# Hybrid block: gated depthwise convolution, sliding-window attention and output projection

A Trainium2 kernel in Tile, and a series of changes to it. Each change is traced through the code, then its result is given.

The kernel handles the sequence in two sweeps of 1024 rows. `sweep` yields projection items whose `blocks` trace three matmuls per contraction step, on high and low parts of the operands. `Line.spend` advances a model clock by 0.6825 per block, and when a delayed chain falls due it traces the chain's next step between blocks; `attention(n)` is such a chain, with its scores and softmax first, then the transposes `tpp` and the `ga` load, then `ov`. The tensor engine runs in the traced order under `manual_schedule`, while work on the other engines may be reordered. Chains share two `tp` PSUM slots and one-slot SBUF tags: `ss` tiles cycle over four tags, `pt` and `qk` tiles over two each, and a tag's next tile waits until every access of the earlier one is finished.

## The inputs

The reference program's inputs, by name, type and shape:

~~~text
x: float32 [1, 2048, 1024]
norm_g: float32 [1, 1024]
w_in: float32 [1, 1024, 7680]
conv_dw_w: float32 [1, 31, 1024]
conv_dw_b: float32 [1, 1024]
conv_ln_g: float32 [1, 1024]
conv_ln_b: float32 [1, 1024]
w_conv_out: float32 [1, 1024, 1024]
attn_sinks: float32 [1, 16]
w_attn_out: float32 [1, 1024, 1024]
w_out: float32 [1, 1024, 1024]
final_norm_g: float32 [1024]
~~~

## The kernel

This version passes the check below.

~~~python
from collections import deque
from contextlib import ExitStack
from itertools import cycle
import numpy as np
import concourse.bass as bass
import concourse.tile as tile
from concourse import mybir
from concourse._compat import with_exitstack
from concourse.masks import make_identity
F32 = mybir.dt.float32
F32R = mybir.dt.float32r
I32 = mybir.dt.int32
AF = mybir.ActivationFunctionType
ALU = mybir.AluOpType
AX = mybir.AxisListType
P = 128
S = 2048
D = 1024
KC = D // P
T = 1024
NSWEEP = S // T
NB = T // P
TH = 512
TAPS = 31
HALO = TAPS - 1
HD = 64
NH = 16
NKV = 4
GQ = NH // NKV
C_GLU_A, C_GLU_B, C_CGATE, C_Q, C_K, C_V, C_AGATE, C_MC, C_MA = (
    0, 1024, 2048, 3072, 4096, 4352, 4608, 5632, 6656)
HH = HD // 2
E_Q, E_K = 3072 // P, 4096 // P
NR = TAPS + 4
EPS = 1e-5
NEG = -1e30
MM_US = 0.2275
LN_LAT = (14.0, 24.0)
LN_EVERY = 1.6
GLU_AFTER = (0, 6, 12, 16, 19, 22, 25, 28)
ROPE_EVERY = 3.2
CONV_EVERY = 2.4
ATT_EVERY = 13.8
LAT = (22.0, 16.0)
PRIO = 60
SCALE = HD ** -0.5
@with_exitstack
def hybrid_block(ctx: ExitStack, tc: tile.TileContext, x, par_d, w_in, w_conv, sinks, w_attn, w_out,
                 fin_g, rope_t, out):
    nc = tc.nc
    pe, act, dve, pool = nc.tensor, nc.scalar, nc.vector, nc.gpsimd
    const = ctx.enter_context(tc.tile_pool(name="const", bufs=1))
    slots = ctx.enter_context(tc.tile_pool(name="slots", bufs=1))
    stage = ctx.enter_context(tc.tile_pool(name="stage", bufs=4))
    work = ctx.enter_context(tc.tile_pool(name="work", bufs=2))
    mm_ps = ctx.enter_context(tc.tile_pool(name="mm_ps", bufs=4, space=bass.MemoryType.PSUM))
    tp_ps = ctx.enter_context(tc.tile_pool(name="tp_ps", bufs=2, space=bass.MemoryType.PSUM))
    cv_ps = ctx.enter_context(tc.tile_pool(name="cv_ps", bufs=1, space=bass.MemoryType.PSUM))
    dram = ctx.enter_context(tc.tile_pool(name="dram", bufs=1, space=bass.MemoryType.DRAM))
    x2, out2 = x[0], out[0]
    wout = w_out[0].rearrange("(k p) e -> p k e", p=P)
    def f(ap):
        return ap.bitcast(F32)
    H = [f"h{i}" for i in range(16)]
    A = [f"a{i}" for i in range(16)]
    C = [f"c{i}" for i in range(8)]
    WIDE = set(C) | {"a14"}
    def slot(tag, shape, dt, name):
        n = int(np.prod(shape[1:]))
        full = HALO + T + 2 if tag in WIDE else 1024
        t = slots.tile([P, full], dt, tag=tag, name=name)
        v = t[:, 0:n]
        if len(shape) == 3:
            v = v.rearrange("p (a b) -> p a b", b=shape[2])
        elif len(shape) == 4:
            v = v.rearrange("p (a b c) -> p a b c", b=shape[2], c=shape[3])
        return v
    def t2k(name, dt=F32):
        return work.tile([P, TH], dt, tag="t2k", name=name, bufs=5)
    rot = {}
    def next_of(key, tags):
        rot.setdefault(key, cycle(range(len(tags))))
        return tags[next(rot[key])]
    def load_first(half):
        xs = []
        for j in range(4):
            r0 = (4 * half + j) * P
            xs.append(slot(A[7 * half + j], [P, D], F32, f"xf{half}_{j}"))
            nc.sync.dma_start(out=xs[-1], in_=x2[r0:r0 + P, :])
        return xs
    x_first = load_first(0)
    ident_r = const.tile([P, P], F32R, name="ident_r")
    ident = f(ident_r)
    ident_0 = slot(A[4], [P, P], F32, "ident_0")
    make_identity(nc, ident_0)
    dve.tensor_copy(out=ident_r, in_=ident_0)
    ones_0 = slot(A[5], [P, P], F32, "ones_0")
    dve.memset(ones_0, 1.0 / D)
    ones = const.tile([P, P], F32R, name="ones")
    dve.tensor_copy(out=ones, in_=ones_0)
    causal = const.tile([P, P], F32, name="causal")
    dve.memset(causal, 1.0)
    pool.affine_select(out=causal, in_=causal, pattern=[[-1, P]], compare_op=ALU.is_ge, fill=0.0,
                       base=0, channel_multiplier=1)
    causal_i = causal.bitcast(I32).unsqueeze(1).broadcast_to([P, 2, P])
    eps = const.tile([P, 2], F32, name="eps_t")
    dve.memset(eps, EPS)
    act.activation(out=eps[:, 1:2], in_=eps[:, 0:1], func=AF.Sqrt)
    eps = eps[:, 0:1]
    sink_bc = const.tile([P, NH], F32, name="sink_bc")
    nsink = const.tile([P, NH], F32, name="nsink")
    nc.sync.dma_start(out=sink_bc, in_=sinks.partition_broadcast(P).rearrange("p o h -> p (o h)"))
    dve.tensor_scalar(out=nsink, in0=sink_bc, scalar1=-1.0, scalar2=None, op0=ALU.mult)
    par = const.tile([P, KC, NR], F32, name="par")
    nc.sync.dma_start(out=par, in_=par_d)
    def tap(c, j):
        return par[:, c, j:j + 1]
    g_norm = par[:, :, TAPS:TAPS + 1]
    def cbias(c):
        return par[:, c, TAPS + 1:TAPS + 2]
    def lng(c):
        return par[:, c, TAPS + 2:TAPS + 3]
    def lnb(c):
        return par[:, c, TAPS + 3:TAPS + 4]
    glu_halo = const.tile([P, KC, HALO], F32, name="glu_halo")
    dve.memset(glu_halo, 0.0)
    spill = {n: dram.tile([NSWEEP * KC, P, T], F32, name=f"d_{n}")
             for n in ("ag", "cg", "ma", "mc")}
    d_q = dram.tile([2, 2, P, S // P, GQ, P], F32, name="d_q")
    d_k = dram.tile([2, 2, P, S], F32, name="d_k")
    d_a = dram.tile([NSWEEP * KC, P, 2, T], F32, name="d_a")
    d_v = dram.tile([2, 2, S // P, P, 2, 2 * HD], F32, name="d_v")
    v_last = const.tile([P, 2, P], F32, name="v_last")
    dve.memset(v_last, 0.0)
    class Line:
        t = 0.0
        late = []
        bg = deque()
        soon = deque()
        bg_t = 0.0
        every = 2.0
        def spend(self, us):
            self.t += us
            if self.soon:
                self.soon.popleft()()
            while True:
                if self.bg and self.bg_t <= self.t:
                    self.bg.popleft()()
                    self.bg_t += self.every
                    continue
                if not self.bg:
                    self.bg_t = max(self.bg_t, self.t)
                due = sorted((c for c in self.late if c[0] <= self.t), key=lambda c: c[0])
                for c in due:
                    if c[2]():
                        self.late.remove(c)
                        self.step(c[1], c[2])
                        break
                else:
                    return
        def step(self, chain, ok):
            with tc.high_priority(offset=2 * PRIO):
                got = next(chain, None)
            if got is not None:
                self.t += got[0]
                self.late.append((self.t + got[1], chain, ok))
        def start(self, chain, ok=lambda: True):
            self.step(chain, ok)
        def after(self, us, chain, ok):
            self.late.append((self.t + us, chain, ok))
        def finish_bg(self):
            while self.bg:
                self.bg.popleft()()
        def finish(self):
            self.finish_bg()
            while self.late:
                self.t = max(self.t, min(c[0] for c in self.late))
                self.spend(0.1)
        def run(self, items):
            held = None
            for item in items:
                item[0]()
                if held is not None:
                    for us in held[1]():
                        self.spend(us)
                held = item
            for us in held[1]():
                self.spend(us)
            self.finish()
    line = Line()
    n_w = 84
    d_lo = dram.tile([n_w, 2, P, 4, P], F32, name="d_lo")
    lo_at, lo_stored = {}, set()
    def split_lo(out_, full, hi, eng):
        eng.tensor_tensor(out=out_, in0=full, in1=f(hi), op=ALU.subtract)
    def load_w(src, name):
        parts = []
        at = lo_at.setdefault((src.tensor.name, src.offset), len(lo_at))
        for kh in range(2):
            raw = stage.tile([P, 4, P], F32, tag="raw", name=f"raw_{name}{kh}")
            nc.sync.dma_start(out=raw, in_=src[:, 4 * kh:4 * kh + 4, :])
            hi = stage.tile([P, 4, P], F32R, tag="whi", name=f"whi_{name}{kh}")
            lo = stage.tile([P, 4, P], F32R, tag="wlo", name=f"wlo_{name}{kh}")
            act.copy(hi, raw)
            if (at, kh) in lo_stored:
                nc.sync.dma_start(out=f(lo), in_=d_lo[at, kh])
            else:
                split_lo(lo, raw, hi, pool)
            parts.append((hi, lo))
        def keep(kh):
            if (at, kh) not in lo_stored:
                lo_stored.add((at, kh))
                nc.sync.dma_start(out=d_lo[at, kh], in_=f(parts[kh][1]))
        return lambda k: (parts[k // 4][0][:, k % 4, :], parts[k // 4][1][:, k % 4, :]), keep
    def project(src, rhs, name, evac, halves=(0, 1)):
        got = {}
        def prefetch():
            got["w"] = load_w(src, name)
        def blocks():
            for half in halves:
                ps = mm_ps.tile([P, TH], F32, tag="mm", name=f"mm_{name}{half}")
                for k in range(KC):
                    whi, wlo = got["w"][0](k)
                    r = rhs(k, half)
                    for i, (a, b) in enumerate(((whi, r[:, 0, :]), (whi, r[:, 1, :]), (wlo, r[:, 0, :]))):
                        pe.matmul(out=ps, lhsT=a, rhs=b, start=(k == 0 and i == 0),
                                  stop=(k == KC - 1 and i == 2))
                    if k == KC - 1:
                        with tc.high_priority(offset=PRIO):
                            evac(half, ps)
                    if half == halves[-1] and k % 4 == 3:
                        got["w"][1](k // 4)
                    yield 3 * MM_US
        def by_halves():
            return [project(src, rhs, f"{name}{h}", evac, (h,)) for h in range(2)]
        return prefetch, blocks, by_halves
    def put_split(dst, src32, lo_eng):
        act.copy(dst[:, 0, :], src32)
        split_lo(dst[:, 1, :], src32, dst[:, 0, :], lo_eng)
    def make_tiles(tags, half, name):
        return [slot(tags[half * 8 + k], [P, 2, TH], F32R, f"{name}{half}_{k}") for k in range(KC)]
    raw_tags = cycle(("raw", "whi", "wlo"))
    def raw_tile(name):
        return stage.tile([P, TH], F32, tag=next(raw_tags), name=name)
    def build_h(s, b, tiles):
        r0 = s * T + b * P
        xt, ss = [], work.tile([P, 2], F32, tag="ss", name=f"ss{s}_{b}")
        for i in range(2):
            xh = raw_tile(f"x{s}_{b}_{i}")
            nc.sync.dma_start(out=xh, in_=x2[r0:r0 + P, i * TH:(i + 1) * TH])
            act.activation(out=t2k(f"sq{s}_{b}_{i}"), in_=xh, func=AF.Square,
                           accum_out=ss[:, i:i + 1])
            xt.append(xh)
        rs = work.tile([P, 2], F32, tag="rs", name=f"rs{s}_{b}")
        dve.tensor_tensor(out=rs[:, 0:1], in0=ss[:, 0:1], in1=ss[:, 1:2], op=ALU.add)
        act.activation(out=rs[:, 1:2], in_=rs[:, 0:1], func=AF.Sqrt, bias=eps, scale=1.0 / D)
        dve.reciprocal(out=rs[:, 0:1], in_=rs[:, 1:2])
        for i in range(2):
            dve.tensor_scalar(out=xt[i], in0=xt[i], scalar1=rs[:, 0:1], scalar2=None, op0=ALU.mult)
        yield 0.0, 8.0
        for i in range(2):
            tp = tp_ps.tile([P, 4, P], F32, tag="tp", name=f"tpx{s}_{b}_{i}")
            for j in range(4):
                pe.transpose(out=tp[:, j, :], in_=xt[i][:, j * P:(j + 1) * P], identity=ident)
            hs = t2k(f"hs{s}_{b}_{i}").rearrange("p (a b) -> p a b", b=P)
            dve.tensor_tensor(out=hs, in0=tp, in1=g_norm[:, 4 * i:4 * i + 4, :].broadcast_to([P, 4, P]),
                              op=ALU.mult)
            c0 = (b % 4) * P
            for j in range(4):
                dst = tiles[4 * i + j]
                act.copy(dst[:, 0, c0:c0 + P], hs[:, j, :])
                split_lo(dst[:, 1, c0:c0 + P], hs[:, j, :], dst[:, 0, c0:c0 + P], dve)
            yield 0.44, (1.0 if i == 0 else 0.0)
    h_tags = [H, H[8:16] + A[0:8]]
    a_tags = [A, H[0:8] + A[8:16]]
    ht = [make_tiles(h_tags[0], 0, "hT0_"), None]
    def build_h_first(half, xs):
        ss = work.tile([P, 2, 4], F32, tag="ss0", name=f"ssf{half}")
        for j in range(4):
            xt = xs[j]
            sq = slot(C[j], [P, D], F32, f"sqf{half}_{j}")
            act.activation(out=sq, in_=xt, func=AF.Square, accum_out=ss[:, 0, j:j + 1])
            act.activation(out=ss[:, 1, j:j + 1], in_=ss[:, 0, j:j + 1], func=AF.Sqrt, bias=eps,
                           scale=1.0 / D)
            dve.reciprocal(out=ss[:, 0, j:j + 1], in_=ss[:, 1, j:j + 1])
            dve.tensor_scalar(out=xt, in0=xt, scalar1=ss[:, 0, j:j + 1], scalar2=None, op0=ALU.mult)
        yield 0.0, 6.0
        if half == 1:
            ht[1] = make_tiles(h_tags[0], 1, "hT0_")
        for k in range(KC):
            tp = tp_ps.tile([P, 4, P], F32, tag="tp", name=f"tpf{half}_{k}")
            for j in range(4):
                pe.transpose(out=tp[:, j, :], in_=xs[j][:, k * P:(k + 1) * P], identity=ident)
            d = ht[half][k].rearrange("p a (j t) -> p a j t", t=P)
            act.activation(out=d[:, 0], in_=tp, func=AF.Copy, scale=g_norm[:, k, :])
            dve.scalar_tensor_tensor(out=d[:, 1], in0=tp, scalar=g_norm[:, k, :], in1=f(d[:, 0]),
                                     op0=ALU.mult, op1=ALU.subtract)
            yield 0.44, 0.8
    def program():
        for s in range(NSWEEP):
            yield from sweep(s)
    def sweep(s):
        AT, HT = a_tags[s], h_tags[s]
        hT = ht if s == 0 else list(ht)
        def h_rhs(k, half):
            return hT[half][k]
        glu_slot = [C[7], C[6], AT[14], C[7], C[6], AT[14], C[7], AT[14]]
        glu, cv, acc, conv_done = {}, {}, {}, []
        csum = work.tile([P, T], F32, tag="ln0", name=f"csum{s}", bufs=1)
        def conv_ops(c):
            ops = []
            def first():
                acc[c] = cv_ps.tile([P, T], F32, tag="acc", name=f"acc{s}_{c}")
                dve.tensor_scalar(out=acc[c], in0=glu[c][:, 0:T], scalar1=tap(c, 0), scalar2=cbias(c),
                                  op0=ALU.mult, op1=ALU.add)
            def nxt(j):
                to = acc[c]
                if j == TAPS - 1:
                    to = cv[c] = slot(C[c], [P, T], F32, f"cv{s}_{c}")
                dve.scalar_tensor_tensor(out=to, in0=glu[c][:, j:j + T], scalar=tap(c, j),
                                         in1=acc[c], op0=ALU.mult, op1=ALU.add)
                if j == TAPS - 1:
                    if not conv_done:
                        pool.tensor_copy(out=csum, in_=cv[c])
                    else:
                        pool.tensor_tensor(out=csum, in0=csum, in1=cv[c], op=ALU.add)
                    conv_done.append(c)
                    if len(conv_done) == KC:
                        line.start(ln_chain())
            ops.append(first)
            for j in range(1, TAPS):
                ops.append(lambda j=j: nxt(j))
            return ops
        def glu_items(c):
            def ev_b(half, ps):
                if half == 0:
                    glu[c] = slot(glu_slot[c], [P, HALO + T], F32, f"glu{s}_{c}")
                    pool.tensor_copy(out=glu[c][:, 0:HALO], in_=glu_halo[:, c, :])
                o = HALO + half * TH
                act.activation(out=glu[c][:, o:o + TH], in_=ps, func=AF.Sigmoid)
            def ev_a(half, ps):
                g = glu[c][:, HALO + half * TH:HALO + (half + 1) * TH]
                dve.tensor_tensor(out=g, in0=ps, in1=g, op=ALU.mult)
                if half == 1:
                    if s + 1 < NSWEEP:
                        pool.tensor_copy(out=glu_halo[:, c, :], in_=glu[c][:, T:T + HALO])
                    line.bg.extend(conv_ops(c))
            return [project(w_in[C_GLU_B // P + c], h_rhs, f"gb{s}_{c}", ev_b),
                    project(w_in[C_GLU_A // P + c], h_rhs, f"ga{s}_{c}", ev_a)]
        stored = set()
        def gate_item(kind, col, func, e):
            def ev(half, ps):
                g = t2k(f"{kind}{s}_{e}_{half}")
                act.activation(out=g, in_=ps, func=func if kind == "ag" else AF.Copy)
                nc.sync.dma_start(out=spill[kind][s * KC + e, :, half * TH:(half + 1) * TH], in_=g)
                if half == 1:
                    stored.add((kind, e))
            return project(w_in[col // P + e], h_rhs, f"{kind}{s}_{e}", ev)
        def load_gate(kind, e, half):
            g = t2k(f"l{kind}{s}_{e}_{half}")
            nc.sync.dma_start(out=g, in_=spill[kind][s * KC + e, :, half * TH:(half + 1) * TH])
            act.activation(out=g, in_=g, func=AF.Silu if kind == "cg" else AF.Sigmoid)
            return g
        cs = {}
        def load_rope():
            for half in range(2):
                cs[half] = slot(AT[11 + half], [P, 2, TH], F32, f"cs{s}_{half}")
                t0 = s * T + half * TH
                nc.sync.dma_start(out=cs[half], in_=rope_t[:, :, t0:t0 + TH])
        def rope_items(name, e, store):
            first = {}
            def ev_a(half, ps):
                t = first[half] = slot(AT[4 + half], [P, 2, TH], F32, f"ra{s}_{name}_{half}")
                dve.tensor_tensor(out=t[:, 0, :], in0=ps, in1=cs[half][:, 0, :], op=ALU.mult)
                dve.tensor_tensor(out=t[:, 1, :], in0=ps, in1=cs[half][:, 1, :], op=ALU.mult)
            def ev_b(half, ps):
                a = first[half]
                b = slot(next_of("rb", [AT[6], AT[13]]), [P, 2, TH], F32, f"rb{s}_{name}_{half}")
                dve.tensor_tensor(out=b[:, 1, :], in0=ps, in1=cs[half][:, 1, :], op=ALU.mult)
                dve.tensor_tensor(out=b[:, 0, :], in0=ps, in1=cs[half][:, 0, :], op=ALU.mult)
                pool.tensor_tensor(out=a[:, 0, :], in0=a[:, 0, :], in1=b[:, 1, :], op=ALU.subtract)
                pool.tensor_tensor(out=a[:, 1, :], in0=a[:, 1, :], in1=b[:, 0, :], op=ALU.add)
                for i in range(2):
                    hl = slot(next_of("hl", AT[7:11]), [P, 2, TH], F32R, f"hl{s}_{name}_{half}_{i}")
                    put_split(hl, a[:, i, :], dve)
                    store(i, half, f(hl))
            return [project(w_in[e], h_rhs, f"{name}a{s}", ev_a),
                    project(w_in[e + 1], h_rhs, f"{name}b{s}", ev_b)]
        def store_k(i, half, hl):
            t0 = s * T + half * TH
            nc.sync.dma_start(out=d_k[:, i, :, t0:t0 + TH].rearrange("a p t -> p a t"), in_=hl)
        def store_q(r):
            def store(i, half, hl):
                b0 = s * NB + 4 * half
                for a in range(2):
                    nc.sync.dma_start(out=d_q[a, i, :, b0:b0 + 4, r, :],
                                      in_=hl[:, a, :].rearrange("p (b t) -> p b t", t=P))
            return store
        def v_item(i):
            def chain(half, vs):
                yield 0.0, 7.0
                tp = tp_ps.tile([P, 4, P], F32, tag="tp", name=f"tpv{s}_{i}_{half}")
                for j in range(4):
                    pe.transpose(out=tp[:, j, :], in_=vs[:, j * P:(j + 1) * P], identity=ident)
                vf, d = (t2k(f"{n}{s}_{i}_{half}").rearrange("p (b c) -> p b c", c=P) for n in ("vf", "vd"))
                act.copy(vf, tp)
                dve.tensor_tensor(out=d[:, 1:4], in0=tp[:, 1:4], in1=vf[:, 0:3], op=ALU.subtract)
                dve.tensor_tensor(out=d[:, 0], in0=tp[:, 0], in1=v_last[:, i], op=ALU.subtract)
                act.copy(v_last[:, i], vf[:, 3])
                b0 = s * NB + 4 * half
                for n, full in enumerate((tp, d)):
                    to = slot(next_of("hl", AT[7:11]), [P, 4, 2, 2 * HD], F32R, f"v{'td'[n]}{s}_{i}_{half}")
                    part = full.rearrange("p b (g d) -> p b g d", d=HD)
                    act.copy(to[:, :, :, 0:HD], part)
                    split_lo(to[:, :, :, HD:], part, to[:, :, :, 0:HD], dve)
                    nc.sync.dma_start(out=d_v[n, i, b0:b0 + 4].rearrange("b p g d -> p b g d"), in_=f(to))
                yield 0.44, 0.0
            def ev(half, ps):
                vs = t2k(f"vs{s}_{i}_{half}")
                act.copy(vs, ps)
                line.start(chain(half, vs))
            return project(w_in[C_V // P + i], h_rhs, f"v{i}{s}", ev)
        vg = {}
        def load_v(n):
            if n >= NKV * NB:
                return
            g, b = divmod(n, NB)
            blk = s * NB + b
            t = vg[n // 4] = slot(AT[15], [P, 2, 4, 2 * HD], F32R, f"vg{s}_{n}")
            j0 = 1 if blk == 0 else 0
            nc.sync.dma_start(out=f(t[:, 0, j0:]),
                              in_=d_v[0, g // 2, blk - 1 + j0:blk + 3, :, g % 2].rearrange("b p d -> p b d"))
            nc.sync.dma_start(out=f(t[:, 1]),
                              in_=d_v[1, g // 2, blk:blk + 4, :, g % 2].rearrange("b p d -> p b d"))
        done, qk = {}, {}
        def load_qk(n):
            if n >= NKV * NB:
                return
            g, b = divmod(n, NB)
            blk = s * NB + b
            t = slot(next_of("qk", AT[11:13]), [P, 2, 4 * P], F32R, f"qk{s}_{n}")
            q, k = t[:, 0, :].rearrange("p (r t) -> p r t", t=P), t[:, 1, :].rearrange("p (a t) -> p a t", a=2)
            qk[n] = (q, k)
            fs = slice(g * HH, (g + 1) * HH)
            for i in range(4):
                nc.sync.dma_start(out=f(q[i * HH:(i + 1) * HH]), in_=d_q[i // 2, i % 2, fs, blk, :, :])
            k0 = max(blk - 1, 0) * P
            nk = (blk + 1) * P - k0
            for i in range(4):
                nc.sync.dma_start(out=f(k[i * HH:(i + 1) * HH, :, 2 * P - nk:]),
                                  in_=d_k[:, i % 2, fs, k0:k0 + nk].rearrange("a p t -> p a t"))
        begun = set()
        def attention(n):
            g, b = divmod(n, NB)
            begun.add(n)
            u = f"{s}_{g}_{b}"
            blk = s * NB + b
            first = blk == 0
            q, k = qk.pop(n)
            load_qk(n + 1)
            scs = []
            for h in range(GQ):
                if h % 2 == 0:
                    scs.append(tp_ps.tile([P, 2, 2, P], F32, tag="tp", name=f"sc{u}_{h // 2}"))
                sc = scs[-1][:, h % 2]
                for j in range(2):
                    if first:
                        o, r = sc[:, 1, :], k[:, j, P:]
                    else:
                        o, r = sc, k[:, j]
                    pe.matmul(out=o, lhsT=q[:, h, :], rhs=r, start=(j == 0), stop=(j == 1))
            ss = slot(next_of("ss", AT[4:7] + AT[13:14]), [P, 1024], F32, f"ss{u}")
            sb = ss[:, 0:512].rearrange("p (h q) -> p h q", q=P)
            oT, ga = (ss[:, c:c + 256].rearrange("p (a q) -> p a q", q=P) for c in (512, 768))
            if first:
                pool.memset(sb, NEG)
            for i, sc in enumerate(scs):
                part = sb[:, 2 * i:2 * i + 2, :]
                if not first:
                    act.copy(part, sc[:, :, 0, :])
                dve.copy_predicated(out=part, mask=causal_i, data=sc[:, :, 1, :])
            st = work.tile([P, 6, GQ], F32, tag="st", name=f"st{u}", bufs=4)
            mx, ngm, es, den, rinv, dlt = (st[:, i, :] for i in range(6))
            hd = slice(g * GQ, (g + 1) * GQ)
            dve.tensor_reduce(out=mx, in_=sb, axis=AX.X, op=ALU.max, negate=True)
            dve.scalar_tensor_tensor(out=ngm, in0=mx, scalar=SCALE, in1=nsink[:, hd], op0=ALU.mult,
                                     op1=ALU.min)
            dve.tensor_tensor(out=dlt, in0=sink_bc[:, hd], in1=ngm, op=ALU.add)
            act.activation(out=es, in_=dlt, func=AF.Exp)
            for h in range(GQ):
                act.activation(out=sb[:, h, :], in_=sb[:, h, :], func=AF.Exp, scale=SCALE,
                               bias=ngm[:, h:h + 1], accum_out=den[:, h:h + 1])
            dve.tensor_tensor(out=den, in0=den, in1=es, op=ALU.add)
            dve.reciprocal(out=rinv, in_=den)
            for h in range(GQ):
                act.activation(out=sb[:, h, :], in_=sb[:, h, :], func=AF.Copy, scale=rinv[:, h:h + 1])
            yield 0.96, LAT[0]
            tpp = tp_ps.tile([P, GQ, P], F32, tag="tp", name=f"tpp{u}")
            for h in range(GQ):
                pe.transpose(out=tpp[:, h, :], in_=sb[:, h, :], identity=ident)
            e2 = slice(s * KC + 2 * g, s * KC + 2 * g + 2)
            qs = slice(b * P, (b + 1) * P)
            nc.sync.dma_start(out=ga, in_=spill["ag"][e2, :, qs].rearrange("c p q -> p c q"))
            pt = slot(next_of("pt", AT[7:9]), [P, 2, GQ, P], F32R, f"pt{u}")
            act.copy(pt[:, 0], tpp)
            split_lo(pt[:, 1], tpp, pt[:, 0], dve)
            if first:
                seq = [(0, 1, pt)]
            else:
                pc = slot(next_of("pc", AT[9:11]), [P, 2, GQ, P], F32R, f"pc{u}")
                pool.affine_select(out=pc, in_=f(pt), pattern=[[0, 2], [0, GQ], [1, P]],
                                   compare_op=ALU.is_ge, fill=0.0, base=0, channel_multiplier=-1)
                seq = [(0, b % 4, pt), (1, b % 4, pc)]
            yield 0.44, LAT[1]
            ov = tp_ps.tile([P, GQ, P], F32, tag="tp", name=f"ov{u}")
            nm = 2 * len(seq)
            for i in range(nm):
                w, j, pp = seq[i // 2]
                pe.matmul(out=ov, lhsT=vg[n // 4][:, w, j], rhs=pp[:, i % 2], start=(i == 0), stop=(i == nm - 1))
            if n % 4 == 3:
                load_v(n + 1)
            ovp = ov.rearrange("p (i r) q -> p i r q", r=2)
            for r, own, other in ((0, slice(0, HD), slice(HD, P)), (1, slice(HD, P), slice(0, HD))):
                act.copy(oT[own], ovp[other, :, r, :])
                dve.tensor_tensor(out=oT[own], in0=ovp[own, :, r, :], in1=oT[own], op=ALU.add)
            pool.tensor_tensor(out=oT, in0=oT, in1=ga, op=ALU.mult)
            hl = sb.rearrange("p (l c) q -> p l c q", c=2)
            act.copy(hl[:, 0].bitcast(F32R), oT)
            split_lo(hl[:, 1].bitcast(F32R), oT, hl[:, 0], pool)
            for i in range(2):
                nc.sync.dma_start(out=d_a[e2, :, i, qs].rearrange("c p q -> p c q"), in_=hl[:, i])
            done[n] = True
            yield nm * MM_US, 0.0
        def start_attention():
            load_qk(0)
            load_v(0)
            for n in range(NKV * NB):
                line.after(22.0 + n * ATT_EVERY, attention(n),
                           lambda n=n: n not in begun or ("ag", 2 * (n // NB) + 1) in stored)
            line.every = CONV_EVERY
            start_tail()
        ln = {}
        def ln_parts(src, name):
            parts = []
            for half in range(2):
                full = src[:, half * TH:(half + 1) * TH]
                hi, lo = (t2k(f"{name}{p}{s}_{half}", F32R) for p in "hl")
                act.copy(hi, full)
                split_lo(lo, full, hi, dve)
                parts.append((hi, lo))
            return parts
        def ln_stats(parts, name):
            st = []
            for half in range(2):
                st.append(tp_ps.tile([P, TH], F32, tag="tp", name=f"{name}{s}_{half}"))
                for i in range(2):
                    pe.matmul(out=st[half], lhsT=ones, rhs=parts[half][i], start=(i == 0), stop=(i == 1))
            return st
        def ln_center(c):
            dve.tensor_tensor(out=cv[c], in0=cv[c], in1=ln["mu"], op=ALU.subtract)
            if c == 0:
                ln["v"] = work.tile([P, T], F32, tag="ln0", name=f"vsum{s}", bufs=1)
            for half in range(2):
                hs = slice(half * TH, (half + 1) * TH)
                if c == 0:
                    act.activation(out=ln["v"][:, hs], in_=cv[c][:, hs], func=AF.Square)
                else:
                    q = t2k(f"sq{s}_{c}_{half}")
                    act.activation(out=q, in_=cv[c][:, hs], func=AF.Square)
                    dve.tensor_tensor(out=ln["v"][:, hs], in0=ln["v"][:, hs], in1=q, op=ALU.add)
        def ln_recip(i):
            r = ln["r"][:, i * (T // 4):(i + 1) * (T // 4)]
            dve.reciprocal(out=r, in_=r)
        def ln_apply(c):
            dve.tensor_tensor(out=cv[c], in0=cv[c], in1=ln["r"], op=ALU.mult)
            act.activation(out=cv[c], in_=cv[c], func=AF.Silu, scale=lng(c), bias=lnb(c))
        def ln_chain():
            parts = ln_parts(csum, "csum")
            yield 0.0, LN_LAT[0]
            st = ln_stats(parts, "lnmu")
            ln["mu"] = slot(AT[14], [P, T], F32, f"mu{s}")
            for half in range(2):
                act.copy(ln["mu"][:, half * TH:(half + 1) * TH], st[half])
            line.every = LN_EVERY
            line.bg.extend([lambda c=c: ln_center(c) for c in range(KC)])
            line.bg.append(lambda: line.start(ln_chain2()))
            yield 4 * MM_US, 0.0
        def ln_chain2():
            parts = ln_parts(ln["v"], "vsum")
            yield 0.0, LN_LAT[1]
            st = ln_stats(parts, "lnvar")
            ln["r"] = work.tile([P, T], F32, tag="ln0", name=f"rstd{s}", bufs=1)
            for half in range(2):
                act.activation(out=ln["r"][:, half * TH:(half + 1) * TH], in_=st[half], func=AF.Sqrt, bias=eps)
            work_ops = [lambda i=i: ln_recip(i) for i in range(4)]
            line.bg.extend(work_ops + [lambda c=c: ln_apply(c) for c in range(KC)])
            line.late.append((line.t, u_chain(), lambda: len(uT) > 0))
            yield 4 * MM_US, 0.0
        aT, uT = [[None] * KC, [None] * KC], []
        def gated(dst, kind, e, half, other):
            g = load_gate(kind, e, half)
            dve.tensor_tensor(out=g, in0=g, in1=other(), op=ALU.mult)
            put_split(dst, g, dve)
        def a_op(e, h):
            aT[h][e] = slot(AT[8 * h + e], [P, 2, TH], F32R, f"aT{s}_{h}_{e}")
            nc.sync.dma_start(out=f(aT[h][e]), in_=d_a[s * KC + e, :, :, h * TH:(h + 1) * TH])
        a_ops = [lambda e=e, h=h: a_op(e, h) for h in range(2) for e in range(KC)]
        def u_op(e, h):
            gated(uT[h][e], "cg", e, h, lambda: cv[e][:, h * TH:(h + 1) * TH])
            stored.add(("u", e, h))
        def u_chain():
            for e in range(KC):
                line.bg.extend([lambda e=e, h=h: u_op(e, h) for h in range(2)])
            return
            yield
        def a_chain():
            for op in a_ops:
                op()
                yield 0.0, 1.5
        def start_tail():
            line.late.append((line.t, a_chain(), lambda: NKV * NB - 1 in done))
        def start_u():
            uT.extend(make_tiles(HT, h, f"uT{s}_") for h in range(2))
        gates = [gate_item("ag", C_AGATE, AF.Silu, e) for e in range(KC)]
        gates += [gate_item("cg", C_CGATE, AF.Silu, e) for e in range(KC)]
        gates += [gate_item("ma", C_MA, AF.Sigmoid, e) for e in range(KC)]
        gates += [gate_item("mc", C_MC, AF.Sigmoid, e) for e in range(KC)]
        line.every = ROPE_EVERY
        def ahead(item, work):
            def blocks():
                work()
                yield from item[1]()
            return item[0], blocks
        others = rope_items("k", E_K, store_k) + [v_item(i) for i in range(2)]
        for r in range(GQ):
            others += rope_items(f"q{r}_", E_Q + 2 * r, store_q(r))
        nqkv = len(others)
        others += gates
        glu_after = list(GLU_AFTER)
        load_rope()
        if s == 0:
            halves = [item[2]() for item in glu_items(0) + others[:1]]
            halves[0][0][0]()
            xs = load_first(1)
            for _ in build_h_first(0, x_first):
                pass
            line.start(build_h_first(1, xs))
            for half in range(2):
                for i, item in enumerate(halves):
                    yield ((lambda: None) if half == i == 0 else item[half][0],) + item[half][1:]
            glu_after.pop(0)
        for i, item in enumerate(others):
            todo = [item] if s or i else []
            if glu_after and i == glu_after[0]:
                glu_after.pop(0)
                todo = glu_items(KC - 1 - len(glu_after)) + todo
            if i == nqkv:
                todo[0] = ahead(todo[0], start_attention)
            yield from todo
        mp = {}
        def ya_item(e, first):
            def ev(half, ps):
                if half == 0:
                    if ("u", e, 1) not in stored:
                        line.finish()
                    mp[e] = slot(C[e], [P, T], F32, f"mp{s}_{e}")
                g = load_gate("ma", e, half)
                dve.tensor_tensor(out=mp[e][:, half * TH:(half + 1) * TH], in0=ps, in1=g, op=ALU.mult)
            prefetch, blocks, _ = project(w_attn[e], lambda k, half: aT[half][k],
                                       f"ya{s}_{e}", ev)
            if not first:
                return prefetch, blocks
            def first_blocks():
                start_u()
                if None in aT[0] + aT[1]:
                    line.finish()
                yield from blocks()
            return prefetch, first_blocks
        mT = []
        def yc_item(e):
            def ev(half, ps):
                if not mT:
                    mT.extend(make_tiles(AT, h, f"mT{s}_") for h in range(2))
                g = load_gate("mc", e, half)
                dve.tensor_tensor(out=g, in0=ps, in1=g, op=ALU.mult)
                pool.tensor_tensor(out=g, in0=g, in1=mp[e][:, half * TH:(half + 1) * TH], op=ALU.add)
                put_split(mT[half][e], g, dve)
            return project(w_conv[e], lambda k, half: uT[half][k], f"yc{s}_{e}", ev)
        yield ya_item(0, True)
        for e in range(1, KC):
            yield ya_item(e, False)
        for e in range(KC):
            yield yc_item(e)
        gb = work.tile([P, D], F32, tag="ln0", name=f"gb{s}", bufs=1)
        nc.sync.dma_start(out=gb, in_=fin_g.partition_broadcast(P))
        y, yss = {}, {}
        nxt_h = s + 1 < NSWEEP
        if nxt_h:
            ht[:] = [make_tiles(h_tags[s + 1], 0, f"hT{s + 1}_"), None]
        wo = {}
        def load_wo(n, k):
            raw = raw_tile(f"rawo{s}_{n}_{k}")
            nc.sync.dma_start(out=raw, in_=wout[:, k, n * TH:(n + 1) * TH])
            w = slot(C[k], [P, 2, TH], F32R, f"wo{s}_{n}_{k}")
            act.copy(w[:, 0, :], raw)
            split_lo(w[:, 1, :], raw, w[:, 0, :], dve)
            wo[(n, k)] = w
        def finish_block(n, b, ps):
            r0 = s * T + b * P
            ns = slice(n * TH, (n + 1) * TH)
            dve.tensor_tensor(out=y[b][:, ns], in0=ps, in1=y[b][:, ns], op=ALU.add)
            act.activation(out=t2k(f"ysq{s}_{n}_{b}"), in_=y[b][:, ns], func=AF.Square,
                           accum_out=yss[b][:, n:n + 1])
            if n == 0:
                return
            rs = work.tile([P, 2], F32, tag="rs", name=f"yrs{s}_{b}")
            dve.tensor_tensor(out=rs[:, 0:1], in0=yss[b][:, 0:1], in1=yss[b][:, 1:2], op=ALU.add)
            act.activation(out=rs[:, 1:2], in_=rs[:, 0:1], func=AF.Sqrt, bias=eps, scale=1.0 / D)
            dve.reciprocal(out=rs[:, 0:1], in_=rs[:, 1:2])
            parts = 2 if s == NSWEEP - 1 and b == NB - 1 else 1
            for i in range(parts):
                cols = slice(i * D // parts, (i + 1) * D // parts)
                dve.scalar_tensor_tensor(out=y[b][:, cols], in0=y[b][:, cols], scalar=rs[:, 0:1],
                                         in1=gb[:, cols], op0=ALU.mult, op1=ALU.mult)
                nc.sync.dma_start(out=out2[r0:r0 + P, cols], in_=y[b][:, cols])
        def out_item(n, b):
            r0 = s * T + b * P
            def prefetch():
                if n == 0:
                    y[b] = slot(HT[b], [P, T], F32, f"y{s}_{b}")
                    nc.sync.dma_start(out=y[b], in_=x2[r0:r0 + P, :])
                    yss[b] = work.tile([P, 2], F32, tag="yss", name=f"yss{s}_{b}", bufs=NB)
            def blocks():
                ps = mm_ps.tile([P, TH], F32, tag="mm", name=f"o{s}_{n}_{b}")
                c0 = (b % 4) * P
                for k in range(KC):
                    m, w = mT[b // 4][k], wo[(n, k)]
                    for i, (a, r) in enumerate(((m[:, 0], w[:, 0]), (m[:, 0], w[:, 1]), (m[:, 1], w[:, 0]))):
                        pe.matmul(out=ps, lhsT=a[:, c0:c0 + P], rhs=r, start=(k == 0 and i == 0),
                                  stop=(k == KC - 1 and i == 2))
                    if n == 0 and b == NB - 1:
                        load_wo(1, k)
                    if k == KC - 1:
                        finish_block(n, b, ps)
                    yield 3 * MM_US
                if nxt_h:
                    if n == 0 and b % 2 == 1:
                        line.start(build_h(s + 1, b // 2, ht[0]))
                    if n == 1 and 3 <= b < 7:
                        if b == 3:
                            ht[1] = make_tiles(h_tags[s + 1], 1, f"hT{s + 1}_")
                        line.start(build_h(s + 1, b + 1, ht[1]))
            return prefetch, blocks
        line.soon.extend([lambda k=k: load_wo(0, k) for k in range(KC)])
        for n in range(2):
            for b in range(NB):
                yield out_item(n, b)
    line.run(program())
def tiles_of(w, cols):
    return np.ascontiguousarray(w[:, cols].reshape(KC, P, -1, P).transpose(2, 1, 0, 3))
def columns():
    cols = np.arange(7680)
    half = np.arange(HH)
    q = [C_Q + (g * GQ + r) * HD + i * HH + half for r in range(GQ) for i in range(2) for g in range(NKV)]
    k = [C_K + g * HD + i * HH + half for i in range(2) for g in range(NKV)]
    cols[C_Q:C_K], cols[C_K:C_V] = np.concatenate(q), np.concatenate(k)
    return cols
def rope_tables():
    inv = (10000.0 ** (-np.arange(0, HD, 2, dtype=np.float32) / np.float32(HD)).astype(np.float64))
    inv = inv.astype(np.float32)
    ang = (np.arange(S, dtype=np.float32)[:, None] * inv[None, :]).astype(np.float32)
    c = np.cos(ang.astype(np.float64)).astype(np.float32)
    n = np.sin(ang.astype(np.float64)).astype(np.float32)
    return np.ascontiguousarray(np.tile(np.stack([c.T, n.T], 1), (NKV, 1, 1)))
def kernel(**inputs):
    import concourse.bacc as _bacc
    from concourse.bass_utils import run_bass_kernel_spmd as _run
    nc = _bacc.Bacc("TRN2", target_bir_lowering=False, num_devices=1,
                     dynamic_dma_scratch_size=2048)
    a = {n: np.asarray(v) for n, v in inputs.items()}
    rows = np.concatenate([a["conv_dw_w"][0], a["norm_g"], a["conv_dw_b"], a["conv_ln_g"], a["conv_ln_b"]])
    allc = np.arange(D)
    given = [
        ("x", a["x"]),
        ("par", rows.reshape(NR, KC, P).transpose(2, 1, 0)),
        ("w_in", tiles_of(a["w_in"][0], columns())),
        ("w_conv_out", tiles_of(a["w_conv_out"][0], allc)),
        ("attn_sinks", a["attn_sinks"]),
        ("w_attn_out", tiles_of(a["w_attn_out"][0], allc)),
        ("w_out", a["w_out"]),
        ("final_norm_g", a["final_norm_g"]),
        ("rope", rope_tables()),
    ]
    arrays, args = {}, []
    for name, a in given:
        a = np.ascontiguousarray(a)
        arrays[f"in_{name}_dram"] = a
        args.append(nc.dram_tensor(f"in_{name}_dram", a.shape, F32, kind="ExternalInput").ap())
    args.append(nc.dram_tensor("out_0_dram", (1, S, D), F32, kind="ExternalOutput").ap())
    with tile.TileContext(nc) as tc:
        with tc.manual_schedule(engines={nc.tensor.engine}):
            hybrid_block(tc, *args)
    r = _run(nc, [arrays], core_ids=[0])
    return r.results[0]["out_0_dram"]
~~~

## The check

Each version is built for the chip and then run in the instruction-level simulator with its race detector on. The run must end, and the outputs must be finite and agree with the reference within bounds. A version can fail by a data race (a PSUM bank conflict among them), a semaphore race, a deadlock, NaN or inf, wrong values, a read of memory that it has not written, or a refusal by the build. The simulator fills memory that was never written with NaN and refuses most reads of bytes that still belong to an earlier tile. Tile gives a tile its slot at its first write; tiles of one tag take their slots in the order in which the code first writes them, while other ready work may be reordered; a deadlock over slots is found when the kernel is built.

## Change 1, to the kernel above

~~~diff
--- before.py
+++ after.py
@@ -41,7 +41,7 @@
 ROPE_EVERY = 3.2
 CONV_EVERY = 2.4
 ATT_EVERY = 13.8
-LAT = (22.0, 16.0)
+LAT = (3.0, 17.5, 16.5)
 PRIO = 60
 SCALE = HD ** -0.5
 @with_exitstack
~~~

The change replaces the two-entry `LAT` with a three-entry tuple, so the first yield of `attention` now waits 3.0 and the second 17.5. Two things are to be checked: whether the tensor engine's new order of `tpp`, `ov` and score writes lets every `tp` slot be released without a circular wait, and whether the `ga` load is still traced after its `spill["ag"]` stores.

Each projection block spends `3 * MM_US` = 0.6825. Counted from `start_attention`, chains 0 and 1 trace scores at 22.5 and 36.5. Their second steps wait for `ag` chunk 1 and run at 45.6 and 46.0, so their `ov` are due at 63.5 and 64.0. Chain 2 traces scores at 49.9 and `tpp` at 54.3. Its `pt` needs `AT[7]`, which chain 0 keeps until its `ov`, so this `tpp` holds one of two `tp` slots. Chain 3's scores, due at 63.4, come next. Both `scs` tiles pass through the other slot in turn, because their copies go to `AT[13]`, which no chain holds. Chain 0's `ov` then takes that slot and frees `AT[7]`, and chain 2's `tpp` is read. Later chains reach `ov` about 23 after their scores, before the `pt` two chains on. No circle forms.

`begun.add(n)` runs in the first step, so the step with the `ga` load waits for `("ag", 2 * (n // NB) + 1) in stored`. That entry follows the chunk's last store, and chunk `2g` is an earlier item.

Verdict: it passes the check.

Result: the version passed the check.

## Change 2, to the kernel above

~~~diff
--- before.py
+++ after.py
@@ -494,7 +494,7 @@
             dve.reciprocal(out=rinv, in_=den)
             for h in range(GQ):
                 act.activation(out=sb[:, h, :], in_=sb[:, h, :], func=AF.Copy, scale=rinv[:, h:h + 1])
-            yield 0.96, LAT[0]
+            yield 0.48, LAT[1]
             tpp = tp_ps.tile([P, GQ, P], F32, tag="tp", name=f"tpp{u}")
             for h in range(GQ):
                 pe.transpose(out=tpp[:, h, :], in_=sb[:, h, :], identity=ident)
~~~

The change lowers the charge at the first yield of `attention` from 0.96 to 0.48 and takes its delay from `LAT[1]` instead of `LAT[0]`. Two things are to be checked: whether the `tpp` and `ov` writes, placed earlier among the chains, take `tp` slots in an order without a circular wait, and whether `spill["ag"]` is stored before the `ga` load is traced.

Blocks spend 0.6825 each from `start_attention`. Scores of chains 0 to 3 are traced at 22.5, 36.0, 49.9 and 63.5. Chain 0's second step is due at 39.0 and is held until `ag` chunk 1 is stored, so its `tpp` comes at 44.6 and its `ov` at 61.7. Chain 1 follows with `tpp` at 53.1 and `ov` at 69.9, and chain 2's `tpp` comes at 66.7.

A `tp` tile can be read and released once its destination has a slot. Chain 2's `pt` reuses `AT[7]` from chain 0, whose `ov` stands earlier. Without the hold, `ov` comes 0.48 + 16 + 0.44 + 16 = 32.9 after the scores. The `pt` two chains on is traced 27.6 + 16.5 = 44.1 after them, and the `ss` four chains on 55.2 after. So each `ov` precedes the scores or `tpp` that need its slots, and no circle forms.

The `ga` load stays in the second step. `n` enters `begun` in the first step, so the test there still demands `ag` chunk `2g+1` in `stored`; chunk `2g` is an earlier item.

Verdict: it passes the check.

Result: the version passed the check.

## Change 3, to the kernel above

~~~diff
--- before.py
+++ after.py
@@ -452,7 +452,6 @@
         begun = set()
         def attention(n):
             g, b = divmod(n, NB)
-            begun.add(n)
             u = f"{s}_{g}_{b}"
             blk = s * NB + b
             first = blk == 0
~~~

The change removes `begun.add(n)` from `attention`, so the set `begun` stays empty and the test passed to `line.after` is always true. Two things are to be checked: whether `spill["ag"]` chunks `2g` and `2g+1` are stored before the second step of `attention(n)` traces its `ga` load, and whether chains stepped without that test keep an order in which every `tp` slot is released.

From `start_attention` the items are `gb` 2, `ga` 2, `ag` 0 and `ag` 1, of sixteen blocks each, and a block spends 0.6825 after its evacuation is traced. Chunk 1's last store is therefore traced in block 64. Chain 0 traces scores after block 33, at 22.52; 0.96 is charged and its second step is due at 45.48. Chain 1 traces scores after block 52 and adds 0.96. Block 63 ends at 44.92 and block 64 at 45.60, so the `ga` load is traced right after that store.

Chains 8, 16 and 24 reach their second steps no sooner than 155, 265 and 376. Chunks 3, 5 and 7 end in blocks 96, 160 and 224, which is 65.5, 109.2 and 152.9 of block time plus under 30 of chain charges.

The order that results is `tpp` 0 at 45.6, `tpp` 1 at 60.0, `ov` 0 at 62.5, `tpp` 2 at 73.4, `ov` 1 at 76.6, scores 4 at 77.5. Chain 2's `pt` reuses `AT[7]` and chain 4's `ss` reuses `AT[4]`, both after chain 0's `ov`. Later chains keep this spacing: `ov` comes about 39.4 after the scores, the `pt` two chains on 27.6 + 23.0 = 50.6 after them, and the `ss` four chains on 55.2 after. So every `tp` reader gets its destination.

Verdict: it passes the check.

Result: the version passed the check.

## Change 4, on top of change 1

~~~diff
--- before.py
+++ after.py
@@ -479,6 +479,8 @@
                 if not first:
                     act.copy(part, sc[:, :, 0, :])
                 dve.copy_predicated(out=part, mask=causal_i, data=sc[:, :, 1, :])
+                if i == 0:
+                    yield 0.48, LAT[0]
             st = work.tile([P, 6, GQ], F32, tag="st", name=f"st{u}", bufs=4)
             mx, ngm, es, den, rinv, dlt = (st[:, i, :] for i in range(6))
             hd = slice(g * GQ, (g + 1) * GQ)
@@ -511,7 +513,7 @@
                 pool.affine_select(out=pc, in_=f(pt), pattern=[[0, 2], [0, GQ], [1, P]],
                                    compare_op=ALU.is_ge, fill=0.0, base=0, channel_multiplier=-1)
                 seq = [(0, b % 4, pt), (1, b % 4, pc)]
-            yield 0.44, LAT[1]
+            yield 0.44, LAT[2]
             ov = tp_ps.tile([P, GQ, P], F32, tag="tp", name=f"ov{u}")
             nm = 2 * len(seq)
             for i in range(nm):
~~~

The change adds a yield after the first pair of heads is copied out of `scs`, and gives the yield before the `ov` work `LAT[2]`. Two things are to be checked: whether the second `scs` tile, held across the new yield, can be read and its `tp` slot released without later tensor work, and whether no chain reuses an `ss` slot before its earlier owner can finish.

All score matmuls stand before the new yield. From there to `yield 0.96, LAT[0]` the chain traces only `act` and `dve` work, and the second `scs` tile is copied into the same `ss` tile as the first. Its release thus needs no later tensor instruction. The tightest point, counted from `start_attention`, is chain 2's `tpp` at 58.4: its `pt` needs `AT[7]`, kept by chain 0 until `ov` at 66.2. Chain 3's scores come between, at 63.7, with one `tp` slot left. The first tile is copied to `AT[13]` and released, the second takes the slot and is copied likewise, and chain 0's `ov` gets it. That frees `AT[7]`, and the `tpp` is read.

The `ss` tags repeat after four chains, which start 13.8 apart, so 55.2 later. A chain not held by the test reaches `ov` 0.48 + 3.0 + 0.96 + 3.0 + 0.44 + 16.5 = 24.4 after its scores. Chain 0, held for `ag` chunk 1, reaches it at 66.2, ahead of chain 4 at 77.2. Each owner finishes first.

Verdict: it passes the check.

Result: the version passed the check.

## Change 5, on top of change 4

~~~diff
--- before.py
+++ after.py
@@ -458,23 +458,20 @@
             first = blk == 0
             q, k = qk.pop(n)
             load_qk(n + 1)
-            scs = []
-            for h in range(GQ):
-                if h % 2 == 0:
-                    scs.append(tp_ps.tile([P, 2, 2, P], F32, tag="tp", name=f"sc{u}_{h // 2}"))
-                sc = scs[-1][:, h % 2]
-                for j in range(2):
-                    if first:
-                        o, r = sc[:, 1, :], k[:, j, P:]
-                    else:
-                        o, r = sc, k[:, j]
-                    pe.matmul(out=o, lhsT=q[:, h, :], rhs=r, start=(j == 0), stop=(j == 1))
             ss = slot(next_of("ss", AT[4:7] + AT[13:14]), [P, 1024], F32, f"ss{u}")
             sb = ss[:, 0:512].rearrange("p (h q) -> p h q", q=P)
             oT, ga = (ss[:, c:c + 256].rearrange("p (a q) -> p a q", q=P) for c in (512, 768))
             if first:
                 pool.memset(sb, NEG)
-            for i, sc in enumerate(scs):
+            for i in range(2):
+                sc = tp_ps.tile([P, 2, 2, P], F32, tag="tp", name=f"sc{u}_{i}")
+                for h in range(2):
+                    for j in range(2):
+                        if first:
+                            o, r = sc[:, h, 1, :], k[:, j, P:]
+                        else:
+                            o, r = sc[:, h], k[:, j]
+                        pe.matmul(out=o, lhsT=q[:, 2 * i + h, :], rhs=r, start=(j == 0), stop=(j == 1))
                 part = sb[:, 2 * i:2 * i + 2, :]
                 if not first:
                     act.copy(part, sc[:, :, 0, :])
@@ -496,7 +493,7 @@
             dve.reciprocal(out=rinv, in_=den)
             for h in range(GQ):
                 act.activation(out=sb[:, h, :], in_=sb[:, h, :], func=AF.Copy, scale=rinv[:, h:h + 1])
-            yield 0.96, LAT[0]
+            yield 0.48, LAT[1]
             tpp = tp_ps.tile([P, GQ, P], F32, tag="tp", name=f"tpp{u}")
             for h in range(GQ):
                 pe.transpose(out=tpp[:, h, :], in_=sb[:, h, :], identity=ident)
~~~

The change moves each pair's score matmuls into the copy loop, so the second pair's follow the yield, and retimes the softmax yield. Two things are to be checked: whether all matmuls reading `q` and `k` of `attention(n)` precede the tensor work needing the next tile in that `AT[11:13]` slot, given where `begun.add(n)` stands, and whether each `sc` tile's `tp` slot is released without later tensor work.

`begun.add(n)` still stands at the top, so the step with the second pair's matmuls waits for `ag` chunk 1. Counted from `start_attention` with blocks of 0.6825, chains 0 and 1 begin at 22.5 and 36.0 and make that step at 44.6 and 45.1. Chain 2, the first tensor reader of the tile that replaces chain 0's in `AT[11]`, begins at 49.7. The `qk` reads are in order.

The delay carries on: `tpp` 0 comes at 62.9 and `ov` 0 is due at 79.9. Chain 2 was not held, and its `tpp` comes at 71.6. Chain 4 is due at 77.2. The tensor order is thus `tpp` 2, chain 4's first `sc`, `ov` 0.

`tpp` 2 takes one `tp` slot; its reader writes `pt` into `AT[7]`, held by chain 0's `pt` until `ov` 0. Chain 4's `sc` takes the other; its copies write `ss` into `AT[4]`, held by chain 0's `ss` until the work after `ov` 0. `ov` 0 needs a `tp` slot, and both of the two are held by tiles that wait for it. The circle closes and the build deadlocks.

Verdict: it deadlocks.

Result: the version deadlocked.

~~~text
DeadlockException: Deadlock detected!
Tile vg0_4_2683 (needed by I-2684, InstDMACopy from kernel.py::431) is waiting for a slot of tag 'a15' of pool 'slots' (bufs=1); all of that tag's slots are held by vg0_0_1725.
Tile glu0_6_4458 (needed by I-4459, InstTensorCopy from kernel.py::338) is waiting for a slot of tag 'c7' of pool 'slots' (bufs=1); all of that tag's slots are held by glu0_3_2389.
Tile qk0_6_2558 (needed by I-2559, InstDMACopy from kernel.py::446) is waiting for a slot of tag 'a11' of pool 'slots' (bufs=1); all of that tag's slots are held by qk0_4_2267.
Tile ss0_0_4_2409 (needed by I-2656, InstDMACopy from kernel.py::502) is waiting for a slot of tag 'a4' of pool 'slots' (bufs=1); all of that tag's slots are held by ss0_0_0_1886.
[cut]
~~~

## Change 6, on top of change 4

~~~diff
--- before.py
+++ after.py
@@ -452,35 +452,32 @@
         begun = set()
         def attention(n):
             g, b = divmod(n, NB)
-            begun.add(n)
             u = f"{s}_{g}_{b}"
             blk = s * NB + b
             first = blk == 0
             q, k = qk.pop(n)
             load_qk(n + 1)
-            scs = []
-            for h in range(GQ):
-                if h % 2 == 0:
-                    scs.append(tp_ps.tile([P, 2, 2, P], F32, tag="tp", name=f"sc{u}_{h // 2}"))
-                sc = scs[-1][:, h % 2]
-                for j in range(2):
-                    if first:
-                        o, r = sc[:, 1, :], k[:, j, P:]
-                    else:
-                        o, r = sc, k[:, j]
-                    pe.matmul(out=o, lhsT=q[:, h, :], rhs=r, start=(j == 0), stop=(j == 1))
             ss = slot(next_of("ss", AT[4:7] + AT[13:14]), [P, 1024], F32, f"ss{u}")
             sb = ss[:, 0:512].rearrange("p (h q) -> p h q", q=P)
             oT, ga = (ss[:, c:c + 256].rearrange("p (a q) -> p a q", q=P) for c in (512, 768))
             if first:
                 pool.memset(sb, NEG)
-            for i, sc in enumerate(scs):
+            for i in range(2):
+                sc = tp_ps.tile([P, 2, 2, P], F32, tag="tp", name=f"sc{u}_{i}")
+                for h in range(2):
+                    for j in range(2):
+                        if first:
+                            o, r = sc[:, h, 1, :], k[:, j, P:]
+                        else:
+                            o, r = sc[:, h], k[:, j]
+                        pe.matmul(out=o, lhsT=q[:, 2 * i + h, :], rhs=r, start=(j == 0), stop=(j == 1))
                 part = sb[:, 2 * i:2 * i + 2, :]
                 if not first:
                     act.copy(part, sc[:, :, 0, :])
                 dve.copy_predicated(out=part, mask=causal_i, data=sc[:, :, 1, :])
                 if i == 0:
                     yield 0.48, LAT[0]
+            begun.add(n)
             st = work.tile([P, 6, GQ], F32, tag="st", name=f"st{u}", bufs=4)
             mx, ngm, es, den, rinv, dlt = (st[:, i, :] for i in range(6))
             hd = slice(g * GQ, (g + 1) * GQ)
@@ -496,7 +493,7 @@
             dve.reciprocal(out=rinv, in_=den)
             for h in range(GQ):
                 act.activation(out=sb[:, h, :], in_=sb[:, h, :], func=AF.Copy, scale=rinv[:, h:h + 1])
-            yield 0.96, LAT[0]
+            yield 0.48, LAT[1]
             tpp = tp_ps.tile([P, GQ, P], F32, tag="tp", name=f"tpp{u}")
             for h in range(GQ):
                 pe.transpose(out=tpp[:, h, :], in_=sb[:, h, :], identity=ident)
~~~

The change moves each pair's score matmuls into the copy loop, moves `begun.add(n)` past the new yield, and retimes the softmax yield. Two things are to be checked: whether the step that loads `ga` still waits for its `spill["ag"]` stores, and whether the second pair's matmuls read `q` and `k` before tensor work that needs the next tile in that `AT[11:13]` slot.

The `ga` load stands after the softmax yield, and `begun.add(n)` now runs in the step just before it. When the load's step falls due, `n` is in `begun`, so the test asks for `ag` chunk `2g+1`. For chain 0 the step is due at 44.4 from `start_attention`. Block 63 ends at 44.9 with chunk 1 unfinished, and the step waits for block 64, at 45.6, after the last store; chunk 0 is an earlier item.

`n` is not in `begun` when the second pair's step is tested, so that step falls due 0.48 + 3.0 = 3.48 after the first and is not held: chain 0 at 22.5 and 26.4, chain 1 at 36.5 and 40.3. `AT[11:13]` alternates, and the scores that need the next tile of a tag come two chains later, 27.6 after. All reads of `q` and `k` precede them.

The `tp` slots follow. `ov` 0 comes at 63.1, before `tpp` 2, due at 72.0, whose `pt` reuses `AT[7]`, and before chain 4 at 77.2, whose `ss` reuses `AT[4]`. Unheld chains reach `ov` about 39 after their start, within the 49 to the `pt` two chains on and the 55.2 to the `ss` four chains on. No circle forms.

Verdict: it passes the check.

Result: the version passed the check.

## Change 7, to the kernel above

~~~diff
--- before.py
+++ after.py
@@ -474,7 +474,15 @@
             oT, ga = (ss[:, c:c + 256].rearrange("p (a q) -> p a q", q=P) for c in (512, 768))
             if first:
                 pool.memset(sb, NEG)
-            for i, sc in enumerate(scs):
+            for i in range(2):
+                sc = tp_ps.tile([P, 2, 2, P], F32, tag="tp", name=f"sc{u}_{i}")
+                for h in range(2):
+                    for j in range(2):
+                        if first:
+                            o, r = sc[:, h, 1, :], k[:, j, P:]
+                        else:
+                            o, r = sc[:, h], k[:, j]
+                        pe.matmul(out=o, lhsT=q[:, 2 * i + h, :], rhs=r, start=(j == 0), stop=(j == 1))
                 part = sb[:, 2 * i:2 * i + 2, :]
                 if not first:
                     act.copy(part, sc[:, :, 0, :])
~~~

The change makes the copy loop allocate two new `sc` tiles and compute the scores again, while the earlier loop that fills `scs` stays. Two things are to be checked: whether the two `tp` slots pass from the `scs` tiles, which now have no reader, to the new `sc` tiles without a deadlock, and whether tiles sharing the name `sc{u}_{i}` are accepted and kept distinct.

Each first step now writes four `tp` tiles in tensor order: two `scs`, then two `sc`. A tile is released when all its accessors are done, and the only accessors of an `scs` tile are its own matmuls. The Trainium skill's TensorE page states that matmuls complete in program order, so the first `sc` takes over the first `scs` slot and the second `sc` the other. The `sc` tiles are copied into `ss`. Charges and delays are unchanged: `ov` comes about 39.4 after its chain's scores, and the next user of that `ss` tag starts 55.2 after them, so the destination is free. `q` and `k` are read within the same step.

`tp_ps.tile` makes a new tile at each call. The kernel already repeats names within a tag: `t2k(f"sq{s}_{b}_{i}")` in `build_h` and `t2k(f"sq{s}_{c}_{half}")` in `ln_center` both give `sq1_1_0`. The copies use the new handle `sc`. Its matmuls take the same heads through `2 * i + h`, and `start=(j == 0)` overwrites, so the earlier scores are not added in.

Verdict: it passes the check.

Result: the version passed the check.

## Change 8, to the kernel above

~~~diff
--- before.py
+++ after.py
@@ -479,6 +479,8 @@
                 if not first:
                     act.copy(part, sc[:, :, 0, :])
                 dve.copy_predicated(out=part, mask=causal_i, data=sc[:, :, 1, :])
+                if i == 0:
+                    yield 0.48, LAT[0]
             st = work.tile([P, 6, GQ], F32, tag="st", name=f"st{u}", bufs=4)
             mx, ngm, es, den, rinv, dlt = (st[:, i, :] for i in range(6))
             hd = slice(g * GQ, (g + 1) * GQ)
~~~

The change adds a yield with delay `LAT[0]`, 22.0 here, between the two pairs of heads in the copy loop of `attention`. Two things are to be checked: whether the second `scs` tile's `tp` slot can be released while other chains run during that yield, and whether each chain's `ov` work precedes the scores of the chain four later, which takes over its `ss` slot.

The score matmuls of both pairs precede the new yield, and the step after it up to `yield 0.96, LAT[0]` has no tensor instruction. The second `scs` tile is copied into the `ss` tile of its own chain. For chains 0 to 3 those tags are free, so their `tp` slots are released whatever other chains trace meanwhile.

Counted from `start_attention`, chain 0 begins at 22.5, and its second step, after 22.0 and `ag` chunk 1, runs at 45.3. A further 22.0 puts `tpp` at 68.7, and 16.0 more makes `ov` due at 85.1. Chain 4 is due at 77.2 and is traced at 77.6, then `tpp` of chain 1 at 82.2, then `ov` 0.

Chain 4's two `scs` tiles take both `tp` slots. Their copies write its `ss` in `AT[4]`, which chain 0's `ss` holds until the work that follows `ov` 0. On the tensor queue `ov` 0 stands behind `tpp` 1, which needs a `tp` slot and has none of the two. The slots wait for `AT[4]`, `AT[4]` for `ov` 0, and `ov` 0 for the slots: a deadlock.

Verdict: it deadlocks.

Result: the version deadlocked.

~~~text
DeadlockException: Deadlock detected!
Tile vg0_4_2868 (needed by I-2869, InstDMACopy from kernel.py::431) is waiting for a slot of tag 'a15' of pool 'slots' (bufs=1); all of that tag's slots are held by vg0_0_1725.
Tile glu0_6_4408 (needed by I-4409, InstTensorCopy from kernel.py::338) is waiting for a slot of tag 'c7' of pool 'slots' (bufs=1); all of that tag's slots are held by glu0_3_2350.
Tile ss0_0_4_2380 (needed by I-2844, InstDMACopy from kernel.py::505) is waiting for a slot of tag 'a4' of pool 'slots' (bufs=1); all of that tag's slots are held by ss0_0_0_1896.
Tile ss0_0_5_2516 (needed by I-2990, InstDMACopy from kernel.py::505) is waiting for a slot of tag 'a5' of pool 'slots' (bufs=1); all of that tag's slots are held by ss0_0_1_2004.
[cut]
~~~
